# A change to a kernel

A Trainium2 kernel in raw Bass. Each change is traced through the code before it is run; then its result is given, and at the end why.

## The inputs

From the reference program:

~~~python
D_MODEL = 1024
BATCH = 1
SEQ = 256
DEPTH = 2
CHUNK = 64
BRANCH_W = 512
N_BRANCH = 3
EPS = 1e-6
SG_BLOCK = 128
SG_GROUPS = 4
SG_GROUP_W = BRANCH_W // SG_GROUPS
MLA_HEADS = 8
MLA_NOPE = 64
MLA_ROPE = 32
MLA_QK = MLA_NOPE + MLA_ROPE
MLA_V = 64
MLA_Q_RANK = 256
MLA_KV_RANK = 128
ROPE_THETA = 10000.0
Q_BLOCK = 128
GLA_HEADS = 4
GLA_DK = 64
GLA_DV = 128
GLA_GATE_RANK = 16
GLA_TAU = 16.0
SPLITS = (BRANCH_W, BRANCH_W, BRANCH_W,
          MLA_Q_RANK, MLA_KV_RANK, MLA_ROPE, MLA_HEADS * MLA_V,
          GLA_HEADS * GLA_DK, GLA_HEADS * GLA_DK, GLA_HEADS * GLA_DV,
          GLA_GATE_RANK, GLA_HEADS * GLA_DV,
          N_BRANCH * D_MODEL)
IN_COLS = sum(SPLITS)
DEPTH_2 = 1
HEAD_DIM = 64
GRID_W = 64
N_MEM = 256
NA_HEADS = 6
NA_WIN_ROWS = 8
NA_WIN_COLS = 16
ML_HEADS = 4
ML_CHUNK = 64
GDN_HEADS = 6
GDN_CHUNK = 64
CONV_K = 5
N_DIR = 2
XA_HEADS = 4
XA_HEAD_DIM = D_MODEL // XA_HEADS
D_FF = 4 * D_MODEL
NA_WIDTH = NA_HEADS * HEAD_DIM
def setup_inputs(seed=0):
    out = dict(first_inputs(seed))
    for name, value in second_inputs(seed + 1).items():
        if name != "x":
            out[name + "_2"] = value
    return out
def setup_inputs(seed=0):
    import zlib
    import numpy as np
    out = dict(_drawn_inputs(seed))
    spreads = {}
    factors = {'sg_ln_g': 8.0,
     'sg_ln_b': 8.0,
     'sg_b': 7.864,
     'mla_cq_g': 8.0,
     'mla_ckv_g': 8.0,
     'mla_q_g': 8.0,
     'mla_k_g': 8.0,
     'gla_o_g': 5.069,
     'norm_mix_w_2': 3.162,
     'na_rel_bias_2': 8.0,
     'ml_i_bias_2': 64.0,
     'ml_norm_w_2': 28.445,
     'gdn_norm_w_2': 8.0,
     'norm_xa_w_2': 8.0,
     'norm_mem_w_2': 8.0,
     'norm_ffn_w_2': 11.812,
     'norm_out_w_2': 8.13}
    for name, (base, spread) in spreads.items():
        noise = np.random.default_rng([zlib.crc32(name.encode()), seed]).standard_normal(out[name].shape)
        drawn = base * np.exp(spread * noise) if base else spread * noise
        out[name] = jnp.asarray(drawn.astype(out[name].dtype))
    for name, factor in factors.items():
        out[name] = (out[name] * factor).astype(out[name].dtype)
    return out
~~~

## The kernel

This version passes the check below. Parts that the changes do not touch are left out, as marked.

~~~python
from contextlib import ExitStack
import numpy as np
import concourse.bass as bass
from concourse import mybir
from concourse.alu_op_type import AluOpType as ALU
F32 = mybir.dt.float32
I32 = mybir.dt.int32
I8 = mybir.dt.int8
ACT = mybir.ActivationFunctionType
X = mybir.AxisListType.X
P = 128
S = 256
T = S // P
D = 1024
KD = D // P
BANK = 512
EPS = 1e-6
NEG = -1e30
DEPTH = 2
CH = 64
COL_U, COL_V, COL_Z = 0, 512, 1024
COL_CQ, COL_CKV, COL_KR, COL_ZB = 1536, 1792, 1920, 1952
COL_QC, COL_KC, COL_VC, COL_GC, COL_ZC, COL_GATE = 2464, 2720, 2976, 3488, 3504, 4016
MH, MQK, NOPE, ROPE = 8, 96, 64, 32
HALF = ROPE // 2
THETA = 10000.0
GH, GDK, GDV, GRANK, GTAU = 4, 64, 128, 16, 16.0
GELU_C = float(np.sqrt(2.0 / np.pi))
SLOTS1 = [(COL_CQ, 416, 1), (COL_ZB, 512, 1), (COL_U, 512, 1), (COL_V, 512, 1), (COL_Z, 512, 1),
          (COL_QC, 512, 1), (COL_GC, 528, 2), (COL_VC, 512, 1)]
NGATE = 6
BRANCHES = (1, 0, 2)
SC = [(0, 0, 8), (1, 0, 4), (1, 4, 4)]
TWO_PI = 2.0 * np.pi
PI_A = 6.28125
PI_B = float(np.float32(np.round((TWO_PI - PI_A) * 2.0 ** 22) / 2.0 ** 22))
PI_C = float(np.float32(TWO_PI - PI_A - PI_B))
ROUND = float(1.5 * 2 ** 23)
NH, HD, GW = 6, 64, 64
MLH = 4
GNH = 6
TAPS = 5
C_MLQ, C_MLK, C_MLV, C_MLO, C_MLI, C_MLF = 1152, 1408, 1664, 1920, 2176, 2184
C_GDQ, C_GDZ = 2192, 3344
SHIFT = C_GDZ - C_GDQ
K_GDZ, K_GDB, K_GDA = C_GDQ, C_GDQ + 384, C_GDQ + 396
SLOTS2 = [(C_GDQ, 512), (C_GDQ + 512, 512), (C_GDQ + 1024, 128)]
SLOTS2T = [(2048, 144, 2048), (C_GDZ, 408, K_GDZ), (0, 512, 0), (512, 512, 512), (1024, 512, 1024), (1536, 512, 1536)]
XH, XD = 4, 256
FF = 4096
SLOT_W = KD * 528
RING = 3
R_NORM, R_MIX, R_XA, R_MEM, R_FFN, R_CQ, R_CKV, R_SGB, R_CONV, R_END = 0, 16, 24, 32, 40, 48, 52, 54, 62, 107
def bc(ap, pos, n):
    dims = [list(d) for d in ap.ap]
    dims.insert(pos, [0, n])
    return bass.AP(tensor=ap.tensor, offset=ap.offset, ap=dims)
def build(nc, A, out):
    ctx = ExitStack()
    with ctx:
        def sb(name, shape, dt=F32):
            return ctx.enter_context(nc.sbuf_tensor(name, shape, dt))
        sems = {}
        made = {}
        def ev(name):
            if name not in sems:
                sems[name] = ctx.enter_context(nc.semaphore(name))
            return sems[name]
        def done(eng, ins, name):
            if isinstance(name, tuple):
                sem, value = name
            else:
                made[name] = made.get(name, 0) + 1
                sem, value = ev(name), made[name]
            ins.then_inc(sem, 1)
            eng.wait_ge(sem, value)
# ... lines 77 to 81 left out
        arena = sb("arena", [P, 23488])
        tiny = sb("tiny", [P, 544])
        ident = sb("ident", [P, P])
        blk = sb("blk", [P, P])
        causal = sb("causal", [P, 2, P])
        ones = sb("ones", [P, P])
        sel = sb("sel", [6, 6, P])
        cols = sb("cols", [P, R_END])
        rin = sb("rin", [P, 32])
# ... lines 91 to 93 left out
        posi = sb("posi", [P, T], I32)
        posf = sb("posf", [P, T])
        freq = sb("freq", [P, HALF])
        trig = sb("trig", [P, 2, T, HALF])
# ... lines 98 to 101 left out
        gdec = sb("gdec", [P, 4])
        level = sb("level", [P, 2, 6, P], I8)
        psum = ctx.enter_context(nc.psum_tensor("psum", [P, 8, BANK], F32))
        def at(where, off, *shape):
            n = int(np.prod(shape))
            ap = where[:, off:off + n]
            if len(shape) == 1:
                return ap
            names = "abcde"[:len(shape)]
            return ap.rearrange("p (%s) -> p %s" % (" ".join(names), " ".join(names)),
                                **dict(zip(names[1:], shape[1:])))
        proj = at(proj_all, 0, T, COL_GATE)
        gate = at(arena, 0, T, 3 * D)
        RA, RB, RC, PB = 6144, 9216, 13312, 17408
# ... lines 116 to 118 left out
        pT = at(arena, RB, 3, MH, P)
        tmp = at(arena, RC, 3072)
        mv = at(arena, RC + 3072, T, MH * NOPE)
        yT = at(arena, RB, 3, 4, S)
        sgw = at(arena, PB, 4, P)
# ... lines 124 to 132 left out
        bgate = at(arena, PB + 5440, 512)
        rows = at(arena, PB + 5952, P)
        N_LAYER_DMA = 11
        N_ROWS_DMA = 9
        N_SECOND_DMA = 30
        merged = at(arena, RA, T, D)
        cn = at(xn, 0, T, 384)
        cT = at(xn, 768, 3, S)
        glrT = at(xn, 0, S)
        gl_la = at(xn, 1024, T, 256)
        gl_b = at(xn, 1536, T, 256)
        gl_qk = at(arena, RA, T, 512)
        gl_ks = at(arena, RA + 1024, T, 256)
# ... lines 146 to 149 left out
        gl_att = at(arena, RB + 1024, T, 4, P)
        gl_o = at(arena, RC, T, 512)
        gl_sq = at(arena, RC + 1024, T, 512)
        proj2 = at(proj_all, 0, T, 2600)
        gd = at(proj_all, 5200, T, 1152)
# ... lines 155 to 159 left out
        PC = 22656
# ... lines 161 to 225 left out
        def open_bank(pe, name, n=1):
            if turn[0] % 8 + n > 8:
                turn[0] += 8 - turn[0] % 8
            b = turn[0] % 8
            turn[0] += n
            for lead, use in sorted({last[c] for c in range(b, b + n) if last[c]}):
                pe.wait_ge(bank_free[lead], use)
            uses[b] += 1
            for c in range(b, b + n):
                last[c] = (b, uses[b])
            assert name not in where, name
            where[name] = (b, uses[b])
            return bank_view(b, n)
        def bank_view(b, n):
            return psum[:, b, :] if n == 1 else psum[:, b:b + n, :].rearrange("p b n -> p (b n)")
        def filled(ins, name):
            ins.then_inc(bank_full[where[name][0]], 1)
        def full(eng, name, n=1):
            b, u = where[name]
            eng.wait_ge(bank_full[b], u)
            return bank_view(b, n)
        def copied(eng, *names):
            for b in sorted({where[n][0] for n in names}):
                eng.wait_ge(bank_free[b], max(where[n][1] for n in names if where[n][0] == b))
        def free(name):
            return bank_free[where[name][0]], where[name][1]
        slots = []
        release = []
        def slot_done(name):
            release.append((bank_full[where[name][0]], where[name][1]))
        def w_cols(w, c0, n):
            slots.append((w[:, c0:c0 + n].rearrange("(k p) n -> p k n", p=P), KD, n))
        def w_rows(w, r0):
            slots.append((w[r0:r0 + 4 * P, :].rearrange("(k p) n -> p k n", p=P), 4, D))
        for l in range(DEPTH):
# ... lines 261 to 286 left out
        def _(pe):
# ... lines 288 to 290 left out
            def take_slot():
                k = used[0]
                used[0] += 1
                pe.wait_ge(ev(f"ring_full{k % RING}"), 16 * (k // RING + 1))
                _, kd, n = slots[k]
                return ring[:, k % RING, 0:kd * n].rearrange("p (k n) -> p k n", n=n)
            def norm_T(i):
                for t in range(T):
                    pe.wait_ge(ev("xn_ready"), T * i + t + 1)
                    for h in range(2):
                        b = open_bank(pe, ("xT", i, t, h))
                        for k in range(4):
                            c = t * D + (4 * h + k) * P
                            m = turn_(b[:, k * P:(k + 1) * P], xn[:, c:c + P], ident[:, :])
                        filled(m, ("xT", i, t, h))
                copied(pe, *[("xT", i, t, h) for t in range(T) for h in range(2)])
            def gemm_cols(tag, lhs, parts=1, bias=None):
                w = take_slot()
                n = w.shape[2] // parts
# ... lines 310 to 335 left out
            def gemm_T(tag, rhs, pairs):
                w = take_slot()
                for g in range(pairs):
                    b = open_bank(pe, (*tag, g))
                    for f in range(2):
                        for k in range(KD):
                            c = (2 * g + f) * P
                            m = mm(b[:, f * S:(f + 1) * S], w[:, k, c:c + P], rhs[:, k, :], start=(k == 0), stop=(k == KD - 1))
                    filled(m, (*tag, g))
                slot_done((*tag, pairs - 1))
            def rows_T(tag, src):
                for t in range(T):
                    for h in range(2):
                        b = open_bank(pe, (*tag, t, h))
                        for k in range(4):
                            m = turn_(b[:, k * P:(k + 1) * P], src[:, t, (4 * h + k) * P:(4 * h + k + 1) * P], ident[:, :])
                        filled(m, (*tag, t, h))
                copied(pe, *[(*tag, t, h) for t in range(T) for h in range(2)])
            pe.wait_ge(ev("const_ready"), 1)
            pe.wait_ge(ev("rows_in"), 16 * N_ROWS_DMA)
            b = open_bank(pe, "cols")
            filled(turn_(b[:, 0:R_END], rows[0:R_END, :], ident[0:R_END, 0:R_END]), "cols")
            for l in range(DEPTH):
                def p1(i):
                    gemm_cols(("p1", l, i), hT, parts=SLOTS1[i][2])
                def gates(i):
                    gemm_cols(("gate", l, i), hT, bias=i)
# ... lines 363 to 403 left out
                    filled(m, ("sc", l, j))
                b = open_bank(pe, ("glrT", l))
                copied(pe, ("p1", l, 6, 0, 0), ("p1", l, 6, 1, 0))
                for t in range(T):
                    m = turn_(b[0:GRANK, t * P:(t + 1) * P], proj[:, t, COL_GC:COL_GC + GRANK], ident[:, :])
                filled(m, ("glrT", l))
                gates(0)
                copied(pe, ("glrT", l))
                b = open_bank(pe, ("gg", l))
                for t in range(T):
                    mm(b[:, t * 256:(t + 1) * 256], glrT[0:GRANK, t * P:(t + 1) * P], wgu[0:GRANK, :], start=True, stop=False)
                    m = mm(b[:, t * 256:(t + 1) * 256], ones[0:1, :], bgu[0:1, :], start=False, stop=True)
                filled(m, ("gg", l))
# ... lines 417 to 433 left out
                pe.wait_ge(ev("la_ready"), l + 1)
                for name, mat in (("gb", causal[:, 0, :]), ("gbl", blk[:, :])):
                    b = open_bank(pe, (name, l))
                    for t in range(T):
# ... lines 438 to 440 left out
                for n in range(1, 3):
                    r = CH * (n % 2)
                    for pr in range(2):
                        c = BANK * (n - 1) + pr
                        m = mm(b[:, c:c + 1], gl_la[r:r + CH, n // 2, pr * P:(pr + 1) * P], ones[r:r + CH, 0:1],
                               start=True, stop=True)
                filled(m, ("gdec", l))
# ... lines 448 to 525 left out
            def turns(name, pieces, rows_=P):
                b = open_bank(pe, name)
                for k, piece in enumerate(pieces):
                    m = turn_(b[0:rows_, k * P:(k + 1) * P], piece, ident[:, :])
                filled(m, name)
            def p2(i):
                gemm_cols(("p2", i), hT)
# ... lines 533 to 699 left out
            GROUPS = [(t, d, z) for t in range(T) for d in range(2) for z in range(2)]
# ... lines 701 to 704 left out
                def product(g):
                    t, d, z = g
                    copied(pe, ("inv0", *g) if k == 1 else ("ty", k - 1, *g))
                    b = open_bank(pe, ("tx", k, *g))
                    for r in range(3):
                        i = 3 * z + r
                        m = mm(b[:, r * P:(r + 1) * P], gd_a[:, t, d, i, :], gd_inv[0][:, t, d, i, :], start=True, stop=True)
                    filled(m, ("tx", k, *g))
# ... lines 713 to 835 left out
        def _(dve):
            V = nc.vector
            def v(ins, name="dve"):
                done(dve, ins, name)
            asked = [0]
            def rsqrt():
                asked[0] += 1
                dve.wait_ge(ev("rs_out"), asked[0])
            def normalise(i, src=None):
                src = x if src is None else src
                dve.wait_ge(ev("ssq_ready"), 2 * (i + 1))
                v(V.tensor_scalar(rin[:, 0:2], ssq[:, 0:2], 1.0 / D, EPS, ALU.mult, ALU.add), "rs_in")
                rsqrt()
                for t in range(T):
                    v(V.tensor_scalar(xn[:, t * D:(t + 1) * D], src[:, t, :], rout[:, t:t + 1], None, ALU.mult), "xn_ready")
            def add_x(tag):
                for t in range(T):
                    for h in range(2):
                        b = full(dve, (*tag, t, h))
                        dst = x[:, t, h * BANK:(h + 1) * BANK]
                        v(V.tensor_tensor(dst, dst, b, ALU.add), free((*tag, t, h)))
            def turned(i, r0, dst):
                for t in range(T):
                    for h in range(2):
                        n = ("xT", i, t, h)
                        b = full(dve, n).rearrange("p (k n) -> p k n", k=4)
                        v(V.tensor_tensor(dst[:, 4 * h:4 * h + 4, t * P:(t + 1) * P], b,
                                          bc(cols[:, r0 + 4 * h:r0 + 4 * h + 4], 2, P), ALU.mult), free(n))
            dve.wait_ge(ev("const_ready"), 1)
            dve.wait_ge(ev("pos_in"), 16)
            v(V.tensor_copy(posf[:, :], posi[:, :]))
            ang = at(tmp, 0, T, HALF)
            ang1 = tmp[:, 0:T * HALF]
            kk = tmp[:, 64:64 + T * HALF]
            for t in range(T):
                v(V.tensor_scalar(ang[:, t, :], freq[:, :], posf[:, t:t + 1], None, ALU.mult))
            v(V.tensor_scalar(kk, ang1, float(1.0 / TWO_PI), None, ALU.mult))
            v(V.tensor_scalar(kk, kk, ROUND, None, ALU.add))
            v(V.tensor_scalar(kk, kk, -ROUND, None, ALU.add))
            for part in (PI_A, PI_B, PI_C):
                v(V.scalar_tensor_tensor(out=ang1, in0=kk, scalar=-part, in1=ang1, op0=ALU.mult, op1=ALU.add))
            v(V.tensor_scalar(ang1, ang1, 3.1415925, -3.1415925, ALU.min, ALU.max))
            v(V.tensor_scalar(kk, ang1, -1.0, None, ALU.mult))
            v(V.tensor_tensor(kk, kk, ang1, ALU.max))
            v(V.tensor_scalar(kk, kk, -1.0, float(np.pi / 2), ALU.mult, ALU.add), "angle_ready")
            dve.wait_ge(ev("trig_ready"), 1)
            v(V.tensor_copy(cols[:, :], full(dve, "cols")[:, 0:R_END]), free("cols"))
            for l in range(DEPTH):
                normalise(l)
                turned(l, R_NORM + KD * l, hT)
                dve.wait_ge(ev("cssq_ready"), l + 1)
                v(V.tensor_scalar(rin[:, 0:2], ssq[:, 4:6], 1.0 / 256, EPS, ALU.mult, ALU.add))
                v(V.tensor_scalar(rin[:, 2:4], ssq[:, 6:8], 1.0 / 128, EPS, ALU.mult, ALU.add), "rs_in")
                rsqrt()
                for t in range(T):
                    v(V.tensor_scalar(cn[:, t, 0:256], proj[:, t, COL_CQ:COL_CQ + 256], rout[:, t:t + 1], None, ALU.mult))
                for t in range(T):
                    ins = V.tensor_scalar(cn[:, t, 256:384], proj[:, t, COL_CKV:COL_CKV + 128], rout[:, 2 + t:3 + t], None,
                                          ALU.mult)
                    v(ins, "cn_ready" if t else "dve")
                for t in range(T):
                    n = ("cT", l, t)
                    b = full(dve, n)
                    v(V.tensor_tensor(cT[:, 0:2, t * P:(t + 1) * P], b[:, 0:256].rearrange("p (k n) -> p k n", k=2),
                                      bc(cols[:, R_CQ + 2 * l:R_CQ + 2 * l + 2], 2, P), ALU.mult))
                    v(V.tensor_scalar(cT[:, 2, t * P:(t + 1) * P], b[:, 256:384], cols[:, R_CKV + l:R_CKV + l + 1], None,
                                      ALU.mult), free(n))
                for t in range(T):
# ... lines 904 to 907 left out
                qk2 = at(arena, RA, 2 * T * MH, MQK)
                v(V.tensor_reduce(ssq[:, 0:32], at(tmp, 0, 32, MQK), X, ALU.add))
                v(V.tensor_scalar(rin[:, :], ssq[:, 0:32], 1.0 / MQK, EPS, ALU.mult, ALU.add), "rs_in")
                rsqrt()
                v(V.tensor_tensor(qk2, qk2, bc(rout[:, :], 2, MQK), ALU.mult))
                for t in range(T):
                    for z in range(2):
                        dst = qk[:, t, z * MH:(z + 1) * MH, :]
                        v(V.tensor_tensor(dst, dst, bc(qk_g[:, z, :], 1, MH), ALU.mult))
                n = 2 * MH * HALF
                for t in range(T):
                    x1, x2 = qk[:, t, :, NOPE:NOPE + HALF], qk[:, t, :, NOPE + HALF:MQK]
                    cos, sin = bc(trig[:, 0, t, :], 1, 2 * MH), bc(trig[:, 1, t, :], 1, 2 * MH)
                    r = [at(tmp, k * n, 2 * MH, HALF) for k in range(4)]
                    v(V.tensor_tensor(r[0], x1, cos, ALU.mult))
                    v(V.tensor_tensor(r[1], x2, sin, ALU.mult))
# ... lines 924 to 927 left out
                uv = proj[:, :, 0:1024]
                th = at(tmp, 0, T, 1024)
                dve.wait_ge(ev("uvsq_ready"), l + 1)
                v(V.tensor_scalar(th, th, 0.044715, 1.0, ALU.mult, ALU.add))
# ... lines 932 to 934 left out
                zz = proj[:, :, COL_Z:COL_Z + 512]
                tz = at(tmp, 2048, T, 512)
                v(V.scalar_tensor_tensor(out=zz, in0=tz, scalar=1.0, in1=zz, op0=ALU.add, op1=ALU.mult), "tmp_free")
                for t in range(T):
                    v(V.bn_stats(stat[:, t, 0:6], proj[:, t, COL_V:COL_V + 512]))
                    v(V.bn_aggr(stat[:, t, 6:8], stat[:, t, 0:6]))
                v(V.tensor_scalar(rin[:, 0:2], stat[:, :, 7], 4 * EPS, None, ALU.add), "rs_in")
                rsqrt()
                for t in range(T):
# ... lines 944 to 950 left out
                for j, (t, h0, hn) in enumerate(SC):
                    n = P * (t + 1)
                    copied(dve, ("sc", l, j))
                    s3 = sc[:, j, :].rearrange("p (h n) -> p h n", n=n)
                    v(V.memset(s3[0:CH, :, n - CH:n], NEG))
                    v(V.tensor_reduce(smax[:, 0:hn], s3, X, ALU.max))
                    v(V.tensor_tensor(s3, s3, bc(smax[:, 0:hn], 2, n), ALU.subtract), "s_ready")
                for j, (t, h0, hn) in enumerate(SC):
# ... lines 959 to 965 left out
                b = full(dve, n).rearrange("p (t n) -> p t n", t=T)
                v(V.tensor_scalar(gl_la, b, 0.0, None, ALU.min), free(n))
                v(V.tensor_tensor(gl_la, gl_la, gl_b, ALU.subtract), "la_ready")
                for t in range(T):
                    n = ("pv", l, t)
                    b = full(dve, n).rearrange("p (h n) -> p h n", h=MH)
                    v(V.tensor_tensor(at(tmp, t * 512, MH, NOPE), b, bc(ssum[:, t * MH:(t + 1) * MH], 2, NOPE), ALU.mult), free(n))
                zb = proj[:, :, COL_ZB:COL_ZB + 512]
                zc = proj[:, :, COL_ZC:COL_ZC + 512]
                dve.wait_ge(ev("zb_ready"), l + 1)
                tb = at(tmp, 1024, T, 512)
                v(V.scalar_tensor_tensor(out=zb, in0=tb, scalar=1.0, in1=zb, op0=ALU.add, op1=ALU.mult))
                v(V.tensor_tensor(zb, zb, at(tmp, 0, T, 512), ALU.mult), "y0_ready")
                tc = at(tmp, 2048, T, 512)
                v(V.scalar_tensor_tensor(out=zc, in0=tc, scalar=1.0, in1=zc, op0=ALU.add, op1=ALU.mult))
                qc, kc = proj[:, :, COL_QC:COL_QC + 256], proj[:, :, COL_KC:COL_KC + 256]
                dve.wait_ge(ev("ge_ready"), l + 1)
                v(V.scalar_tensor_tensor(out=gl_qk[:, :, 0:256], in0=gl_e, scalar=GDK ** -0.5, in1=qc, op0=ALU.mult,
                                         op1=ALU.mult))
                v(V.tensor_tensor(gl_qk[:, :, 256:512], gl_e2, kc, ALU.mult))
                b = full(dve, ("gbl", l)).rearrange("p (t n) -> p t n", t=T)
                v(V.tensor_tensor(gl_b, b, gl_b, ALU.subtract), free(("gbl", l)))
# ... lines 988 to 999 left out
                for t in range(T):
                    n = ("gatt", l, t)
                    b = full(dve, n, 2)
                    for z in range(2):
                        ins = V.tensor_tensor(gl_att[:, t, 2 * z:2 * z + 2, :],
                                              b[:, z * BANK:z * BANK + 256].rearrange("p (h n) -> p h n", h=2),
                                              bc(causal[:, 0, :], 1, 2), ALU.mult)
                        v(ins, free(n) if z else "dve")
                n = ("sgT", l)
                b = full(dve, n).rearrange("p (g n) -> p g n", g=4)
                v(V.tensor_copy(sgwT[:, :, :], b))
                v(V.memset(sgwT[CH:P, :, 0:CH], 0.0), free(n))
                for t in range(T):
                    n = ("sv", l, t)
                    b = full(dve, n)
                    for g in range(4):
                        u = proj[:, t, g * P:(g + 1) * P]
                        c = R_SGB + 4 * l + g
                        last_one = (t, g) == (T - 1, 3)
                        v(V.scalar_tensor_tensor(out=u, in0=b[:, g * P:(g + 1) * P], scalar=cols[:, c:c + 1], in1=u,
# ... lines 1020 to 1029 left out
                v(V.tensor_scalar(rin[:, 0:8], ssq[:, 0:8], 1.0 / GDV, EPS, ALU.mult, ALU.add), "rs_in")
# ... lines 1031 to 1055 left out
                def tap(k):
                    c = R_CONV + 9 * k + j
                    return cols[:, c:c + 1]
# ... lines 1059 to 1204 left out
                v(V.tensor_scalar(rin[:, 0:T * heads], ssq[:, 0:T * heads], 1.0 / HD, EPS, ALU.mult, ALU.add), "rs_in")
# ... lines 1206 to 1222 left out
            v(V.tensor_scalar(rin[:, 0:24], ssq[:, 0:24], 4 * EPS, None, ALU.add), "rs_in")
# ... lines 1224 to 1273 left out
            GROUPS = [(t, d, z) for t in range(T) for d in range(2) for z in range(2)]
# ... lines 1275 to 1324 left out
            for t in range(T):
                for g in range(2):
                    n = ("xs", t, g)
                    b = full(dve, n).rearrange("p (h n) -> p h n", h=2)
                    v(V.tensor_reduce(smax[:, 0:2], b, X, ALU.max))
                    v(V.tensor_tensor(x_s[:, t, 2 * g:2 * g + 2, :], b, bc(smax[:, 0:2], 2, S), ALU.subtract), free(n))
            for t in range(T):
# ... lines 1332 to 1336 left out
            normalise(5)
            turned(5, R_FFN, hT)
            for i in range(16):
                copied(dve, ("f1", i // 2, i % 2))
# ... lines 1341 to 1349 left out
        def _(act):
            AC = nc.scalar.activation
            def a(ins, name="act"):
                done(act, ins, name)
            def quad(tag):
                return [(*tag, t, h) for t in range(T) for h in range(2)]
            def squares(src=None):
                src = x if src is None else src
                for t in range(T):
                    a(AC(tmp[:, 0:D], src[:, t, :], ACT.Square, accum_out=ssq[:, t:t + 1]), "ssq_ready")
            def copy_out(name, dst, n, shape=None, scale=1.0, func=ACT.Copy, rows_=P, banks=1):
                b = full(act, name, banks)[0:rows_, 0:n]
                if shape:
                    b = b.rearrange("p (a b) -> p a b", a=shape)
                a(AC(dst, b, func, scale=scale), free(name))
            act.wait_ge(ev("angle_ready"), 1)
            a(AC(trig[:, 1, :, :], at(arena, RC, T, HALF), ACT.Sin))
            a(AC(trig[:, 0, :, :], at(arena, RC + 64, T, HALF), ACT.Sin), "trig_ready")
            for l in range(DEPTH):
                def p1(i):
                    c0, n, parts = SLOTS1[i]
                    n //= parts
                    for t in range(T):
                        for q in range(parts):
                            copy_out(("p1", l, i, t, q), proj[:, t, c0 + q * n:c0 + (q + 1) * n], n)
                def gates(i):
                    for t in range(T):
                        copy_out(("gate", l, i, t, 0), gate[:, t, i * BANK:(i + 1) * BANK], BANK, scale=0.5, func=ACT.Tanh)
                if l == 0:
                    act.wait_ge(ev("x_in"), 16)
                else:
                    copied(act, *quad(("wo", l - 1)))
                squares()
                p1(0)
                for t in range(T):
                    a(AC(tmp[:, 0:256], proj[:, t, COL_CQ:COL_CQ + 256], ACT.Square, accum_out=ssq[:, 4 + t:5 + t]))
                for t in range(T):
                    a(AC(tmp[:, 0:128], proj[:, t, COL_CKV:COL_CKV + 128], ACT.Square, accum_out=ssq[:, 6 + t:7 + t]),
                      "cssq_ready" if t else "act")
                p1(1)
                p1(2)
                for t in range(T):
                    for h in range(2):
                        copy_out(("uq", l, t, h), qk[:, t, 4 * h:4 * h + 4, :], 384, shape=4)
                        n = ("ukv", l, t, h)
                        b = full(act, n).rearrange("p (h n) -> p h n", h=4)
# ... lines 1396 to 1398 left out
                act.wait_ge(ev("kr_ready"), l + 1)
                a(AC(at(arena, RC, 32, MQK), at(arena, RA, 32, MQK), ACT.Square), "qsq_ready")
                p1(3)
                p1(4)
                act.wait_ge(ev("qk_ready"), l + 1)
                a(AC(at(tmp, 0, T, 1024), proj[:, :, 0:1024], ACT.Square), "uvsq_ready")
                p1(5)
                act.wait_ge(ev("uvarg_ready"), l + 1)
                a(AC(tmp[:, 0:2048], tmp[:, 0:2048], ACT.Tanh, scale=GELU_C))
                a(AC(at(tmp, 2048, T, 512), proj[:, :, COL_Z:COL_Z + 512], ACT.Tanh, scale=0.5), "uvtanh_ready")
                for t in range(T):
                    for g in range(4):
# ... lines 1411 to 1451 left out
            def p2(i):
                _, n, c = SLOTS2T[i]
                for t in range(T):
                    copy_out(("p2", i, t, 0), proj2[:, t, c:c + n], n)
# ... lines 1456 to 1517 left out
            GROUPS = [(t, d, z) for t in range(T) for d in range(2) for z in range(2)]
# ... lines 1519 to 1567 left out
        def _(pool):
            G = nc.gpsimd
            def g(ins, name="pool"):
                done(pool, ins, name)
            def across(ap, n):
                return bass.AP(tensor=ap.tensor, offset=ap.offset, ap=[[0, P], [1, n]])
            def powers(n):
                for _ in range(n):
                    k = made.get("rs_out", 0)
                    pool.wait_ge(ev("rs_in"), k + 1)
                    g(G.tensor_tensor(rout[:, :], rin[:, :], mhalf[:, :], ALU.pow), "rs_out")
            pool.dma_start(posi[:, :], A["positions"].rearrange("a (t p) -> p (a t)", p=P),
                           allow_slow_non_contiguous=True).then_inc(ev("pos_in"), 16)
            for r0, src in ((R_NORM, A["norm_g"].rearrange("l (k p) -> (l k) p", p=P)),
                            (R_MIX, A["norm_mix_w_2"].rearrange("l (k p) -> (l k) p", p=P)),
                            (R_XA, A["norm_xa_w_2"].rearrange("l (k p) -> (l k) p", p=P)),
                            (R_MEM, A["norm_mem_w_2"].rearrange("l (k p) -> (l k) p", p=P)),
                            (R_FFN, A["norm_ffn_w_2"].rearrange("l (k p) -> (l k) p", p=P)),
                            (R_CQ, A["mla_cq_g"].rearrange("l (k p) -> (l k) p", p=P)),
                            (R_CKV, A["mla_ckv_g"]),
                            (R_SGB, A["sg_b"].rearrange("l g p -> (l g) p")),
                            (R_CONV, A["gdn_conv_w_2"][0].rearrange("k (j p) -> (k j) p", p=P))):
                pool.dma_start(rows[r0:r0 + src.shape[0], :], src).then_inc(ev("rows_in"), 16)
            g(G.memset(ones[:, :], 1.0))
            g(G.memset(ident[:, :], 0.0))
            g(G.affine_select(out=ident[:, :], in_=ident[:, :], compare_op=ALU.not_equal, fill=1.0, base=0,
                              pattern=[[-1, P]], channel_multiplier=1))
            g(G.memset(blk[:, :], 0.0))
            for r in (0, CH):
                g(G.memset(blk[r:r + CH, r:r + CH], 1.0))
            g(G.affine_select(out=causal[:, 0, :], in_=blk[:, :], compare_op=ALU.is_ge, fill=0.0, base=0,
                              pattern=[[1, P]], channel_multiplier=-1))
            g(G.affine_select(out=causal[:, 1, :], in_=blk[:, :], compare_op=ALU.is_ge, fill=0.0, base=0,
                              pattern=[[-1, P]], channel_multiplier=1))
            g(G.memset(sel[:, :, :], 0.0))
            g(G.affine_select(out=sel[:, :, :], in_=sel[:, :, :], compare_op=ALU.not_equal, fill=1.0, base=0,
                              pattern=[[-1, 6], [0, P]], channel_multiplier=1))
            g(G.memset(level[:, :, :, :], 0))
            for k in range(6):
                w = 2 ** k
                for side in range(2):
                    m = level[:, side, k, :].rearrange("p (b w) -> p b w", w=2 * w)
                    m = m[:, :, w:2 * w] if side == 0 else m[:, :, 0:w]
                    g(G.memset(m, 1))
                    low = side * w
                    g(G.affine_select(out=m, in_=m, compare_op=ALU.is_ge, fill=0.0, base=-low, pattern=[[-2 * w, P // (2 * w)], [0, w]],
                                      channel_multiplier=1))
                    g(G.affine_select(out=m, in_=m, compare_op=ALU.is_ge, fill=0.0, base=low + w - 1,
                                      pattern=[[2 * w, P // (2 * w)], [0, w]], channel_multiplier=-1))
            g(G.memset(mhalf[:, :], -0.5))
            g(G.memset(rin[:, :], 1.0))
            for i in range(HALF):
                f = np.float32(1.0) / np.power(np.float32(THETA), np.float32(i) * np.float32(2.0) / np.float32(ROPE))
                g(G.memset(freq[:, i:i + 1], float(np.float32(f))), "const_ready" if i == HALF - 1 else "pool")
            for l in range(DEPTH):
                if l:
                    copied(pool, *[("wo", l - 1, t, h) for t in range(T) for h in range(2)])
                for dst, src in ((sgw, A["sg_w"][l].rearrange("g i j -> i g j")),
                                 (ln_g, across(A["sg_ln_g"][l], 512)),
                                 (ln_b, across(A["sg_ln_b"][l], 512)),
                                 (wuq, A["mla_w_uq"][l].rearrange("(k p) n -> p k n", p=P)),
                                 (wukv, A["mla_w_ukv"][l]),
                                 (qk_g[:, 0, :], across(A["mla_q_g"][l], MQK)),
                                 (qk_g[:, 1, :], across(A["mla_k_g"][l], MQK)),
                                 (o_g, across(A["gla_o_g"][l], GDV)),
                                 (wgu[0:GRANK, :], A["gla_w_gate"][l]),
                                 (bgu[0:1, :], A["gla_b_gate"][l:l + 1, :]),
                                 (bgate[0:6, :], A["b_gate"][l].rearrange("(a n) -> a n", n=BANK))):
                    pool.dma_start(dst, src).then_inc(ev("layer_in"), 16)
                powers(5)
            copied(pool, *[("wo", DEPTH - 1, t, h) for t in range(T) for h in range(2)])
            bias = A["na_rel_bias_2"]
            rows_n, cols_n = bias.shape[2], bias.shape[3]
            for t in range(T):
                for rl in range(2):
                    for h in range(NH):
                        off = h * rows_n * cols_n + (7 - 2 * t - rl) * cols_n + 15 - 63
                        src = bass.AP(tensor=bias.tensor, offset=bias.offset + off, ap=[[1, 64], [cols_n, 4], [1, GW]])
                        dst = na_raw[64 * rl:64 * rl + 64, t, h, :].rearrange("p (a b) -> p a b", a=4)
                        pool.dma_start(dst, src).then_inc(ev("second_in"), 16)
            for dst, src in ((ml_w, across(A["ml_norm_w_2"][0], 256)), (gd_w, across(A["gdn_norm_w_2"][0], 384)),
                             (if_b[:, 0:8], across(A["ml_i_bias_2"][0], 8)), (if_b[:, 8:16], across(A["ml_f_bias_2"][0], 8)),
                             (dt_b, across(A["gdn_dt_bias_2"][0], 12)), (a_log, across(A["gdn_a_log_2"][0], 12))):
                pool.dma_start(dst, src).then_inc(ev("second_in"), 16)
            g(G.memset(mirror, 0.0))
            for r in range(2):
                m64 = mirror[:, 64 * r:64 * r + 64]
                g(G.affine_select(out=m64, in_=m64, compare_op=ALU.not_equal, fill=1.0, base=-63 - 64 * r,
                                  pattern=[[1, 64]], channel_multiplier=1))
            g(G.memset(na_mask, 0.0))
            for r in range(2):
                lo, hi = na_mask[64 * r:64 * r + 64, 0:48], na_mask[64 * r:64 * r + 64, 16:64]
                g(G.affine_select(out=lo, in_=lo, compare_op=ALU.is_ge, fill=NEG, base=8, pattern=[[1, 48]], channel_multiplier=-1))
                g(G.affine_select(out=hi, in_=hi, compare_op=ALU.is_ge, fill=NEG, base=7 - 16, pattern=[[-1, 48]],
                                  channel_multiplier=1))
            for d in range(2):
                g(G.tensor_tensor(nstrict[:, d, :], ident[:, :], causal[:, d, :], ALU.subtract))
            g(G.memset(first[:, :, :], 0.0))
            for r in range(2):
                g(G.memset(first[64 * r:64 * r + 1, r, :], 1.0), "second_const" if r else "pool")
            powers(4)
            pool.wait_ge(ev("mixed_ready"), 1)
            pool.dma_start(mem[:, :, :], A["mem_2"][0].rearrange("(t p) d -> p t d", p=P)).then_inc(ev("tail_in"), 16)
            pool.dma_start(out_g, across(A["norm_out_w_2"], D)).then_inc(ev("tail_in"), 16)
            powers(4)
        @block.sync
        def _(sp_):
            sp_.dma_start(x[:, :, :], A["x"][0].rearrange("(t p) d -> p t d", p=P)).then_inc(ev("x_in"), 16)
            for k, (src, kd, n) in enumerate(slots):
                if k >= RING:
                    sem, value = release[k - RING]
                    sp_.wait_ge(sem, value)
                dst = ring[:, k % RING, 0:kd * n].rearrange("p (k n) -> p k n", n=n)
                sp_.dma_start(dst, src).then_inc(ev(f"ring_full{k % RING}"), 16)
            for t in range(T):
                sp_.wait_ge(ev("out_ready"), t + 1)
                sp_.dma_start(out[0, t * P:(t + 1) * P, :], xn[:, t * D:(t + 1) * D]).then_inc(ev("stored"), 16)
            sp_.wait_ge(ev("stored"), 16 * T)
_INS = ['x', 'positions', 'norm_g', 'w_in', 'b_gate', 'sg_ln_g', 'sg_ln_b', 'sg_w', 'sg_b', 'mla_cq_g', 'mla_ckv_g',
        'mla_w_uq', 'mla_w_ukv', 'mla_q_g', 'mla_k_g', 'gla_w_gate', 'gla_b_gate', 'gla_o_g', 'w_branch', 'w_out',
        'mem_2', 'norm_mix_w_2', 'w_in_2', 'na_rel_bias_2', 'ml_i_bias_2', 'ml_f_bias_2', 'ml_norm_w_2',
        'gdn_conv_w_2', 'gdn_a_log_2', 'gdn_dt_bias_2', 'gdn_norm_w_2', 'w_out_2', 'norm_xa_w_2', 'norm_mem_w_2',
        'w_xq_2', 'w_xkv_2', 'w_xo_2', 'norm_ffn_w_2', 'w_ff1_2', 'w_ff2_2', 'norm_out_w_2']
def kernel(**inputs):
    import numpy as _np
# ... lines 1693 to 1697 left out
    for name in _INS:
        a = _np.ascontiguousarray(inputs[name])
        arrays[f"in_{name}"] = a
        args[name] = nc.dram_tensor(f"in_{name}", a.shape, _mybir.dt.from_np(a.dtype), kind="ExternalInput").ap()
    out = nc.dram_tensor("out_0", (1, S, D), F32, kind="ExternalOutput").ap()
# ... lines 1703 to 1706 left out
~~~

## The check

Each version is built for the chip and then run in the instruction-level simulator with its race detector on. The run must end, and the outputs must be finite and agree with the reference within bounds. A version can fail by a data race, a semaphore race, a deadlock, NaN or inf, wrong values, a read of memory that it has not written, or a refusal by the build. The simulator fills memory that was never written with NaN and refuses most reads of bytes that still belong to an earlier tile. The race detector takes semaphore waits and drains, with what follows from them, as order. Queue order serves between TensorE's matmuls and transposes, except in the row-tile case below; on another engine it does not order a compute instruction's write after an earlier compute instruction's read, whatever the distance. It also counts as data races, when nothing orders them, two engines on one PSUM bank and 32-partition quadrant, reads included; two matmuls from different row tiles of one tiling mode into one bank and quadrant; and two Pool instructions in which different Q7 cores both read or both write the same 16 partitions, the cores being counted from each operand's start partition. A wait on an engine's compute instruction covers its earlier compute instructions. Most reads of SBUF or PSUM bytes last written under another tensor's name are refused, padding included.

## Change 1, to the kernel above

~~~diff
--- before.py
+++ after.py
@@ -136,6 +136,7 @@
         N_ROWS_DMA = 9
         N_SECOND_DMA = 30
         merged = at(arena, RA, T, D)
+        ang, ang1, ang2 = at(arena, 0, T, HALF), at(arena, 0, T * HALF), at(arena, 64, T * HALF)
         cn = at(xn, 0, T, 384)
         cT = at(xn, 768, 3, S)
         glrT = at(xn, 0, S)
@@ -407,6 +408,7 @@
                 for t in range(T):
                     m = turn_(b[0:GRANK, t * P:(t + 1) * P], proj[:, t, COL_GC:COL_GC + GRANK], ident[:, :])
                 filled(m, ("glrT", l))
+                pe.wait_ge(ev("const_ready"), 2)
                 gates(0)
                 copied(pe, ("glrT", l))
                 b = open_bank(pe, ("gg", l))
@@ -861,28 +863,29 @@
                         b = full(dve, n).rearrange("p (k n) -> p k n", k=4)
                         v(V.tensor_tensor(dst[:, 4 * h:4 * h + 4, t * P:(t + 1) * P], b,
                                           bc(cols[:, r0 + 4 * h:r0 + 4 * h + 4], 2, P), ALU.mult), free(n))
-            dve.wait_ge(ev("const_ready"), 1)
-            dve.wait_ge(ev("pos_in"), 16)
-            v(V.tensor_copy(posf[:, :], posi[:, :]))
-            ang = at(tmp, 0, T, HALF)
-            ang1 = tmp[:, 0:T * HALF]
-            kk = tmp[:, 64:64 + T * HALF]
-            for t in range(T):
-                v(V.tensor_scalar(ang[:, t, :], freq[:, :], posf[:, t:t + 1], None, ALU.mult))
-            v(V.tensor_scalar(kk, ang1, float(1.0 / TWO_PI), None, ALU.mult))
-            v(V.tensor_scalar(kk, kk, ROUND, None, ALU.add))
-            v(V.tensor_scalar(kk, kk, -ROUND, None, ALU.add))
-            for part in (PI_A, PI_B, PI_C):
-                v(V.scalar_tensor_tensor(out=ang1, in0=kk, scalar=-part, in1=ang1, op0=ALU.mult, op1=ALU.add))
-            v(V.tensor_scalar(ang1, ang1, 3.1415925, -3.1415925, ALU.min, ALU.max))
-            v(V.tensor_scalar(kk, ang1, -1.0, None, ALU.mult))
-            v(V.tensor_tensor(kk, kk, ang1, ALU.max))
-            v(V.tensor_scalar(kk, kk, -1.0, float(np.pi / 2), ALU.mult, ALU.add), "angle_ready")
-            dve.wait_ge(ev("trig_ready"), 1)
-            v(V.tensor_copy(cols[:, :], full(dve, "cols")[:, 0:R_END]), free("cols"))
+            def rotary_tables():
+                dve.wait_ge(ev("pos_in"), 16)
+                v(V.tensor_copy(posf[:, :], posi[:, :]))
+                for t in range(T):
+                    v(V.tensor_scalar(ang[:, t, :], freq[:, :], posf[:, t:t + 1], None, ALU.mult))
+                v(V.tensor_scalar(ang2, ang1, float(1.0 / TWO_PI), None, ALU.mult))
+                v(V.tensor_scalar(ang2, ang2, ROUND, None, ALU.add))
+                v(V.tensor_scalar(ang2, ang2, -ROUND, None, ALU.add))
+                for part in (PI_A, PI_B, PI_C):
+                    v(V.scalar_tensor_tensor(out=ang1, in0=ang2, scalar=-part, in1=ang1, op0=ALU.mult, op1=ALU.add))
+                v(V.tensor_scalar(ang1, ang1, 3.1415925, -3.1415925, ALU.min, ALU.max))
+                v(V.tensor_scalar(ang2, ang1, -1.0, None, ALU.mult))
+                v(V.tensor_tensor(ang2, ang2, ang1, ALU.max))
+                v(V.tensor_scalar(ang2, ang2, -1.0, float(np.pi / 2), ALU.mult, ALU.add), "angle_ready")
             for l in range(DEPTH):
+                if l == 0:
+                    dve.wait_ge(ev("const_ready"), 1)
                 normalise(l)
+                if l == 0:
+                    v(V.tensor_copy(cols[:, :], full(dve, "cols")[:, 0:R_END]), free("cols"))
                 turned(l, R_NORM + KD * l, hT)
+                if l == 0:
+                    rotary_tables()
                 dve.wait_ge(ev("cssq_ready"), l + 1)
                 v(V.tensor_scalar(rin[:, 0:2], ssq[:, 4:6], 1.0 / 256, EPS, ALU.mult, ALU.add))
                 v(V.tensor_scalar(rin[:, 2:4], ssq[:, 6:8], 1.0 / 128, EPS, ALU.mult, ALU.add), "rs_in")
@@ -914,6 +917,8 @@
                     for z in range(2):
                         dst = qk[:, t, z * MH:(z + 1) * MH, :]
                         v(V.tensor_tensor(dst, dst, bc(qk_g[:, z, :], 1, MH), ALU.mult))
+                if l == 0:
+                    dve.wait_ge(ev("trig_ready"), 1)
                 n = 2 * MH * HALF
                 for t in range(T):
                     x1, x2 = qk[:, t, :, NOPE:NOPE + HALF], qk[:, t, :, NOPE + HALF:MQK]
@@ -978,6 +983,8 @@
                 v(V.tensor_tensor(zb, zb, at(tmp, 0, T, 512), ALU.mult), "y0_ready")
                 tc = at(tmp, 2048, T, 512)
                 v(V.scalar_tensor_tensor(out=zc, in0=tc, scalar=1.0, in1=zc, op0=ALU.add, op1=ALU.mult))
+                if l == 0:
+                    dve.wait_ge(ev("const_ready"), 2)
                 qc, kc = proj[:, :, COL_QC:COL_QC + 256], proj[:, :, COL_KC:COL_KC + 256]
                 dve.wait_ge(ev("ge_ready"), l + 1)
                 v(V.scalar_tensor_tensor(out=gl_qk[:, :, 0:256], in0=gl_e, scalar=GDK ** -0.5, in1=qc, op0=ALU.mult,
@@ -1362,9 +1369,6 @@
                 if shape:
                     b = b.rearrange("p (a b) -> p a b", a=shape)
                 a(AC(dst, b, func, scale=scale), free(name))
-            act.wait_ge(ev("angle_ready"), 1)
-            a(AC(trig[:, 1, :, :], at(arena, RC, T, HALF), ACT.Sin))
-            a(AC(trig[:, 0, :, :], at(arena, RC + 64, T, HALF), ACT.Sin), "trig_ready")
             for l in range(DEPTH):
                 def p1(i):
                     c0, n, parts = SLOTS1[i]
@@ -1376,7 +1380,7 @@
                     for t in range(T):
                         copy_out(("gate", l, i, t, 0), gate[:, t, i * BANK:(i + 1) * BANK], BANK, scale=0.5, func=ACT.Tanh)
                 if l == 0:
-                    act.wait_ge(ev("x_in"), 16)
+                    act.wait_ge(ev("x_in"), 16 * T)
                 else:
                     copied(act, *quad(("wo", l - 1)))
                 squares()
@@ -1386,6 +1390,10 @@
                 for t in range(T):
                     a(AC(tmp[:, 0:128], proj[:, t, COL_CKV:COL_CKV + 128], ACT.Square, accum_out=ssq[:, 6 + t:7 + t]),
                       "cssq_ready" if t else "act")
+                if l == 0:
+                    act.wait_ge(ev("angle_ready"), 1)
+                    a(AC(trig[:, 1, :, :], ang, ACT.Sin))
+                    a(AC(trig[:, 0, :, :], at(arena, 64, T, HALF), ACT.Sin), "trig_ready")
                 p1(1)
                 p1(2)
                 for t in range(T):
@@ -1578,48 +1586,41 @@
                     g(G.tensor_tensor(rout[:, :], rin[:, :], mhalf[:, :], ALU.pow), "rs_out")
             pool.dma_start(posi[:, :], A["positions"].rearrange("a (t p) -> p (a t)", p=P),
                            allow_slow_non_contiguous=True).then_inc(ev("pos_in"), 16)
-            for r0, src in ((R_NORM, A["norm_g"].rearrange("l (k p) -> (l k) p", p=P)),
-                            (R_MIX, A["norm_mix_w_2"].rearrange("l (k p) -> (l k) p", p=P)),
-                            (R_XA, A["norm_xa_w_2"].rearrange("l (k p) -> (l k) p", p=P)),
-                            (R_MEM, A["norm_mem_w_2"].rearrange("l (k p) -> (l k) p", p=P)),
-                            (R_FFN, A["norm_ffn_w_2"].rearrange("l (k p) -> (l k) p", p=P)),
-                            (R_CQ, A["mla_cq_g"].rearrange("l (k p) -> (l k) p", p=P)),
-                            (R_CKV, A["mla_ckv_g"]),
-                            (R_SGB, A["sg_b"].rearrange("l g p -> (l g) p")),
-                            (R_CONV, A["gdn_conv_w_2"][0].rearrange("k (j p) -> (k j) p", p=P))):
-                pool.dma_start(rows[r0:r0 + src.shape[0], :], src).then_inc(ev("rows_in"), 16)
             g(G.memset(ones[:, :], 1.0))
             g(G.memset(ident[:, :], 0.0))
             g(G.affine_select(out=ident[:, :], in_=ident[:, :], compare_op=ALU.not_equal, fill=1.0, base=0,
                               pattern=[[-1, P]], channel_multiplier=1))
-            g(G.memset(blk[:, :], 0.0))
-            for r in (0, CH):
-                g(G.memset(blk[r:r + CH, r:r + CH], 1.0))
-            g(G.affine_select(out=causal[:, 0, :], in_=blk[:, :], compare_op=ALU.is_ge, fill=0.0, base=0,
-                              pattern=[[1, P]], channel_multiplier=-1))
-            g(G.affine_select(out=causal[:, 1, :], in_=blk[:, :], compare_op=ALU.is_ge, fill=0.0, base=0,
-                              pattern=[[-1, P]], channel_multiplier=1))
-            g(G.memset(sel[:, :, :], 0.0))
-            g(G.affine_select(out=sel[:, :, :], in_=sel[:, :, :], compare_op=ALU.not_equal, fill=1.0, base=0,
-                              pattern=[[-1, 6], [0, P]], channel_multiplier=1))
-            g(G.memset(level[:, :, :, :], 0))
-            for k in range(6):
-                w = 2 ** k
-                for side in range(2):
-                    m = level[:, side, k, :].rearrange("p (b w) -> p b w", w=2 * w)
-                    m = m[:, :, w:2 * w] if side == 0 else m[:, :, 0:w]
-                    g(G.memset(m, 1))
-                    low = side * w
-                    g(G.affine_select(out=m, in_=m, compare_op=ALU.is_ge, fill=0.0, base=-low, pattern=[[-2 * w, P // (2 * w)], [0, w]],
-                                      channel_multiplier=1))
-                    g(G.affine_select(out=m, in_=m, compare_op=ALU.is_ge, fill=0.0, base=low + w - 1,
-                                      pattern=[[2 * w, P // (2 * w)], [0, w]], channel_multiplier=-1))
             g(G.memset(mhalf[:, :], -0.5))
             g(G.memset(rin[:, :], 1.0))
             for i in range(HALF):
                 f = np.float32(1.0) / np.power(np.float32(THETA), np.float32(i) * np.float32(2.0) / np.float32(ROPE))
                 g(G.memset(freq[:, i:i + 1], float(np.float32(f))), "const_ready" if i == HALF - 1 else "pool")
+            def masks():
+                g(G.memset(blk[:, :], 0.0))
+                for r in (0, CH):
+                    g(G.memset(blk[r:r + CH, r:r + CH], 1.0))
+                g(G.affine_select(out=causal[:, 0, :], in_=blk[:, :], compare_op=ALU.is_ge, fill=0.0, base=0,
+                                  pattern=[[1, P]], channel_multiplier=-1))
+                g(G.affine_select(out=causal[:, 1, :], in_=blk[:, :], compare_op=ALU.is_ge, fill=0.0, base=0,
+                                  pattern=[[-1, P]], channel_multiplier=1))
+                g(G.memset(sel[:, :, :], 0.0))
+                g(G.affine_select(out=sel[:, :, :], in_=sel[:, :, :], compare_op=ALU.not_equal, fill=1.0, base=0,
+                                  pattern=[[-1, 6], [0, P]], channel_multiplier=1))
+                g(G.memset(level[:, :, :, :], 0))
+                for k in range(6):
+                    w = 2 ** k
+                    for side in range(2):
+                        m = level[:, side, k, :].rearrange("p (b w) -> p b w", w=2 * w)
+                        m = m[:, :, w:2 * w] if side == 0 else m[:, :, 0:w]
+                        g(G.memset(m, 1))
+                        low = side * w
+                        g(G.affine_select(out=m, in_=m, compare_op=ALU.is_ge, fill=0.0, base=-low, pattern=[[-2 * w, P // (2 * w)], [0, w]],
+                                          channel_multiplier=1))
+                        g(G.affine_select(out=m, in_=m, compare_op=ALU.is_ge, fill=0.0, base=low + w - 1,
+                                          pattern=[[2 * w, P // (2 * w)], [0, w]], channel_multiplier=-1),
+                          "const_ready" if (k, side) == (5, 1) else "pool")
             for l in range(DEPTH):
+                powers(1)
                 if l:
                     copied(pool, *[("wo", l - 1, t, h) for t in range(T) for h in range(2)])
                 for dst, src in ((sgw, A["sg_w"][l].rearrange("g i j -> i g j")),
@@ -1634,7 +1635,11 @@
                                  (bgu[0:1, :], A["gla_b_gate"][l:l + 1, :]),
                                  (bgate[0:6, :], A["b_gate"][l].rearrange("(a n) -> a n", n=BANK))):
                     pool.dma_start(dst, src).then_inc(ev("layer_in"), 16)
-                powers(5)
+                powers(1)
+                if l == 0:
+                    masks()
+                powers(3)
+            powers(1)
             copied(pool, *[("wo", DEPTH - 1, t, h) for t in range(T) for h in range(2)])
             bias = A["na_rel_bias_2"]
             rows_n, cols_n = bias.shape[2], bias.shape[3]
@@ -1665,14 +1670,25 @@
             g(G.memset(first[:, :, :], 0.0))
             for r in range(2):
                 g(G.memset(first[64 * r:64 * r + 1, r, :], 1.0), "second_const" if r else "pool")
-            powers(4)
+            powers(3)
             pool.wait_ge(ev("mixed_ready"), 1)
             pool.dma_start(mem[:, :, :], A["mem_2"][0].rearrange("(t p) d -> p t d", p=P)).then_inc(ev("tail_in"), 16)
             pool.dma_start(out_g, across(A["norm_out_w_2"], D)).then_inc(ev("tail_in"), 16)
             powers(4)
         @block.sync
         def _(sp_):
-            sp_.dma_start(x[:, :, :], A["x"][0].rearrange("(t p) d -> p t d", p=P)).then_inc(ev("x_in"), 16)
+            for t in range(T):
+                sp_.dma_start(x[:, t, :], A["x"][0, t * P:(t + 1) * P, :]).then_inc(ev("x_in"), 16)
+            for r0, src in ((R_NORM, A["norm_g"].rearrange("l (k p) -> (l k) p", p=P)),
+                            (R_MIX, A["norm_mix_w_2"].rearrange("l (k p) -> (l k) p", p=P)),
+                            (R_XA, A["norm_xa_w_2"].rearrange("l (k p) -> (l k) p", p=P)),
+                            (R_MEM, A["norm_mem_w_2"].rearrange("l (k p) -> (l k) p", p=P)),
+                            (R_FFN, A["norm_ffn_w_2"].rearrange("l (k p) -> (l k) p", p=P)),
+                            (R_CQ, A["mla_cq_g"].rearrange("l (k p) -> (l k) p", p=P)),
+                            (R_CKV, A["mla_ckv_g"]),
+                            (R_SGB, A["sg_b"].rearrange("l g p -> (l g) p")),
+                            (R_CONV, A["gdn_conv_w_2"][0].rearrange("k (j p) -> (k j) p", p=P))):
+                sp_.dma_start(rows[r0:r0 + src.shape[0], :], src).then_inc(ev("rows_in"), 16)
             for k, (src, kd, n) in enumerate(slots):
                 if k >= RING:
                     sem, value = release[k - RING]
~~~

### Trace

1. Inventory, in diff order.
   - New names `ang`, `ang1`, `ang2` on `arena` columns 0..31 and 64..95, inside `gate` (0..6143).
   - PE: `const_ready` >= 2 before `gates(0)`.
   - DVE: the angle block becomes `rotary_tables()`, called after `turned` at l = 0; the `cols` copy moves after `normalise(0)`.
   - DVE: `trig_ready` is waited for before the rotation, and `const_ready` >= 2 before the `gl_qk` work.
   - ACT: the two Sin instructions move from the top to after `cssq_ready`; the `x_in` wait becomes 32.
   - Pool: row DMAs leave; blk/causal/sel/level become `masks()`; `powers` calls are regrouped.
   - SP: two x DMAs and nine row DMAs come before the weight slots.

2. Angle scratch. Who else touches arena 0..95? `gate` is written by ACT's `copy_out(("gate", ...))` Tanh copies. DVE's last write there increments `angle_ready`, and ACT waits on it before the Sins. Each Sin goes through `a`, which waits for its completion, and any gate copy follows in ACT's program. So DVE's accesses and ACT's reads precede the overwrite. RA starts at 6144, so qk does not touch it. The `ang` view is [P, 2, 16] = 32 columns; the cosine argument is read at 64, where `ang2` is. The old tmp place would have met ACT's four Squares after p1(0); the new place does not. Where `hT` lies is left out.

3. Inputs of the angle block. `freq` is finished by the 16th memset, which carries the first `const_ready`; DVE waits for 1 before `normalise(0)`, hence before the block. `posi` is covered by `pos_in` >= 16, one DMA. Each DVE instruction is followed by its own wait through `v`, so the in-place chain ang1/ang2 is ordered. The Vector page's stale read-after-write hazard does not arise.

4. Cycle between ACT and DVE? ACT at l = 0: x_in 32, squares (ssq_ready 2), p1(0), four Squares, cssq_ready 1, then angle_ready 1. DVE: const_ready 1, ssq_ready 2, rs_in 1, rs_out 1, xn_ready 2, cols, turned, rotary, then cssq_ready 1. DVE reaches angle_ready without needing cssq_ready, and needs from ACT only ssq_ready, which is earlier. PE needs ident, rows, xn_ready and the four xT copies before p1(0); DVE supplies the last two before the rotary block. No circle.

5. PSUM bank of `cols`. PE opens it as bank 0, use 1; xT takes banks 1 to 4, p1(0) banks 5 and 6, p1(1) bank 7 then bank 0 again. The second use of bank 0 waits for `bank_free[0]` >= 1, which DVE's `cols` copy gives before `turned`. The delayed copy blocks nothing that DVE needs: `normalise(0)` uses no PE result. `turned` reads `cols` after the copy's own semaphore wait. Bank order holds.

6. Rows and x. Rows go to arena PB + 5952..6079; bgate ends at PB + 5952, so the layer DMAs do not overlap them. PE still waits `rows_in` >= 16 * 9 = 144, the count of nine DMAs. The DMA page warns that partial counts on a shared semaphore prove nothing; 144 and 32 are both full totals. For x, `x[:, t, :]` is [128, 1024] per DMA, t = 0, 1, both fp32 without cast, so a sync-queue issue is legal. DVE's read of x comes after ssq_ready, hence after x_in. The stream of ring slots on SP follows with its own semaphores.

7. Initial constants. Before the first `const_ready` Pool now writes ones, ident, mhalf, rin and freq. PE's first transposes need ident; DVE's first `rs_in` write needs rin's memset finished; `powers` needs mhalf. All are inside the first increment or on Pool, with `g` waits.

8. Does anything read a mask before it exists? The masks' last affine_select (k = 5, side = 1) gives `const_ready` 2; `g` waits after every Pool instruction, so that increment covers all of them. PE's printed reads are causal[:, 0, :] and blk for "gb" and "gbl", after `gates(0)`, so after the wait. `ones` in gdec and gg is in the first set. If the bias path of gemm_cols reads `sel`, its first gate call is also behind the wait; that body, and lines 363 to 403, are left out. DVE's `bc(causal...)` at gatt follows its own wait for 2. Later layers inherit both waits. The masks stay private to Pool until then.

9. Count of `powers`. Before: 5 + 5 + 4 + 4 = 18. Now: (1 + 1 + 3) twice, then 1 + 3 + 4 = 18. `k` is taken from `made`, so call n waits `rs_in` >= n: first l = 0 call 1, cssq call 2, then masks, calls 3 to 5; l = 1 gives 6 to 10; call 11 follows; 12 to 14; 15 to 18. No request is left unserved.

10. Can the regrouping lock up? At l = 0 the layer DMAs wait for rs_in 1, which needs x, ACT and DVE only; consumers of `layer_in` come later on DVE. Masks come after call 2 and wait for nothing, so PE's wait for 2 ends. At l = 1 call 6 needs `normalise(1)`, which needs ACT's squares, released by wo(0). Even a PE wait on `layer_in` ahead of norm_T(1) would not hold call 6 up. Call 11 serves what must be `normalise(2)` before the second-part DMAs; it would lock if DVE or ACT waited for `second_in` or `second_const` before that norm. The DVE and ACT lines there are left out, so nothing printed shows such a wait.

11. Rotation. The first printed use of `trig` is `cos, sin = bc(trig...)`, with r[0] written next; the `trig_ready` >= 1 wait stands just before the loop. Between ACT's Sins and DVE's wait, ACT proceeds to p1(1), p1(2) and the uq copies without needing the rotation. Layer 1 reads the same table unchanged. The values are computed by the same formula, so accuracy is unaltered.

12. Weighing. No printed access is unordered, and no wait lacks its increment. The riskiest new access is ACT's Tanh copy into `gate` over the angle scratch; `act.wait_ge(ev("angle_ready"), 1)` with the Sins' own completion waits closes it. The remaining doubt is unseen early mask readers and the order around call 11. The forecast is a pass.

Verdict before the run: it passes the check (chance of passing: 88 in 100).

### Result

The version passed the check.

## Why change 1 passed

A near version failed with a data race:

~~~text
RaceCondition: Single-core race (core 0)
WRITE(rin) without proper synchronization with prior op WRITE(rin) which is Pool instruction #11, but this WRITE is only synchronized with Pool instructions through #4.
Prior Instruction I-6769 :  PL Memset wait:S[pool]>=4 out=[dt.float32@rin_set:[[32, 128], [1, 32]]] mode=Const constant=1065353216  update:S[pool]++1
[cut]
~~~

From that version to this one:

~~~diff
--- before.py
+++ after.py
@@ -879,4 +879,6 @@
                 v(V.tensor_scalar(ang2, ang2, -1.0, float(np.pi / 2), ALU.mult, ALU.add), "angle_ready")
             for l in range(DEPTH):
+                if l == 0:
+                    dve.wait_ge(ev("const_ready"), 1)
                 normalise(l)
                 if l == 0:
@@ -884,5 +886,4 @@
                 turned(l, R_NORM + KD * l, hT)
                 if l == 0:
-                    dve.wait_ge(ev("const_ready"), 1)
                     rotary_tables()
                 dve.wait_ge(ev("cssq_ready"), l + 1)
~~~

The easiest place to break was the start of DVE's layer loop. The change removes the top-of-DVE pair `dve.wait_ge(ev("const_ready"), 1)` and the angle block, and `normalise(l)` then writes `rin[:, 0:2]` early. Pool also writes that buffer with `g(G.memset(rin[:, :], 1.0))`. Before that write DVE otherwise waits only on `ssq_ready`, and no printed ACT line ahead of the squares waits on Pool.

The passing version puts the `const_ready` wait directly before `normalise(l)` at l = 0. The increment sits on the 16th `freq` memset, which Pool issues after `rin`'s, and `g` waits after each instruction, so the memset is finished.

The near version had the wait after `turned`, just before `rotary_tables()`. Its message fits: WRITE(rin) against a prior Pool Memset, constant 1065353216 (1.0 in fp32), waiting `S[pool]>=4`. Four `g` instructions precede it: `ones`, two on `ident`, `mhalf`. The later writer is not named; likely it is the first `tensor_scalar` into `rin[:, 0:2]`. Why ordering reached Pool instruction #4 is not printed.

The rule, from the message, is that two writes of the same bytes on different engines need a semaphore order. The skill's overview likewise says that engines synchronise only through semaphores.

On a chip. No chip run of this version is shown, and a pass in the simulator leaves that open.

The trace in hindsight. The forecast was right. Steps 3 and 7 together decided it: step 7 says "DVE's first rs_in write needs rin's memset finished", and step 3 places DVE's wait for 1 before `normalise(0)`. The last step nevertheless named the gate scratch as the riskiest access.

Step 10 is false in "which needs x, ACT and DVE only": rs_in 1 also needs Pool's first `const_ready`, through that same DVE wait. It is harmless, since Pool increments before call 1. Its clause "consumers of `layer_in` come later on DVE" is also too narrow: PE's printed matmuls read `wgu` and `bgu`, which those DMAs fill. That is harmless too, since rs_in 1 needs nothing from PE.

The counts hold: 18 power calls before and after, waits of 144 and 32, rows at PB + 5952..6079. Step 5's bank sequence rested on the left-out `gemm_cols` and PE lines. The pass settles, for the simulator, the doubts about early mask readers and about call 11.

To carry over. When a start-up wait is moved down past relocated work, check every buffer that the awaited engine initialises, including a mere memset of scratch such as `rin`, against the first write or read that now comes earlier than the wait.
